# A change to a kernel

A Trainium2 kernel in Tile for eight cores. Each change is traced through the code before it is run; then its result is given, and at the end why.

## The inputs

From the reference program:

~~~python
D_MODEL = 1024
BATCH = 1
SEQ = 1024
DEPTH = 2
CHUNK = 64
N_META = 16
N_MIXERS = 2
EPS = 1e-6
GLA_HEADS = 4
GLA_KEY = D_MODEL // 2
GLA_DK = GLA_KEY // GLA_HEADS
GLA_DV = D_MODEL // GLA_HEADS
GLA_GATE_RANK = 16
GLA_TAU = 16.0
GLA_IN = 2 * GLA_KEY + 2 * D_MODEL
ATT_HEADS = 8
ATT_HEAD_DIM = D_MODEL // ATT_HEADS
KV_LATENT = 256
IDX_HEADS = 8
IDX_DIM = 64
TOPK_MAX = 256
Q_BLOCK = 128
DSA_IN = ATT_HEADS * ATT_HEAD_DIM + KV_LATENT + IDX_HEADS * IDX_DIM + IDX_DIM + IDX_HEADS
REL_BUCKETS = 32
REL_MAX_DIST = 128
D_FF = -(-(8 * D_MODEL) // (3 * 256)) * 256
N_GLA = (DEPTH + 1) // 2
N_DSA = DEPTH // 2
kernel_name = "hybrid_gla_dsa_streaming_trunk"
_drawn_inputs = setup_float32
def setup_float32(seed: int = 0) -> dict:
    key = jax.random.key(0)
    ks = jax.random.split(key, 20)
    nrm = lambda k, shape, fan_in: jax.random.normal(k, shape, jnp.float32) * fan_in ** -0.5
    gain = lambda k, shape: 1.0 + 0.05 * jax.random.normal(k, shape, jnp.float32)
    return {
        "x": jax.random.normal(ks[0], (BATCH, SEQ, D_MODEL), jnp.float32),
        "meta": jax.random.normal(ks[1], (N_META, D_MODEL), jnp.float32),
        "norm_mix": gain(ks[2], (DEPTH, D_MODEL)),
        "norm_ffn": gain(ks[3], (DEPTH, D_MODEL)),
        "norm_final": gain(ks[4], (D_MODEL,)),
        "gla_w_in": nrm(ks[5], (N_GLA, D_MODEL, GLA_IN), D_MODEL),
        "gla_w_a1": nrm(ks[6], (N_GLA, D_MODEL, GLA_GATE_RANK), D_MODEL),
        "gla_w_a2": nrm(ks[7], (N_GLA, GLA_GATE_RANK, GLA_KEY), GLA_GATE_RANK),
        "gla_b_a": 0.1 * jax.random.normal(ks[8], (N_GLA, GLA_KEY), jnp.float32),
        "gla_g_out": gain(ks[9], (N_GLA, D_MODEL)),
        "gla_w_out": nrm(ks[10], (N_GLA, D_MODEL, D_MODEL), D_MODEL),
        "dsa_w_in": nrm(ks[11], (N_DSA, D_MODEL, DSA_IN), D_MODEL),
        "dsa_g_kv": gain(ks[12], (N_DSA, KV_LATENT)),
        "dsa_w_uk": nrm(ks[13], (N_DSA, ATT_HEADS, KV_LATENT, ATT_HEAD_DIM), KV_LATENT),
        "dsa_w_uv": nrm(ks[14], (N_DSA, ATT_HEADS, KV_LATENT, ATT_HEAD_DIM), KV_LATENT),
        "dsa_w_out": nrm(ks[15], (N_DSA, ATT_HEADS * ATT_HEAD_DIM, D_MODEL), ATT_HEADS * ATT_HEAD_DIM),
        "rel_bias": 0.5 * jax.random.normal(ks[16], (REL_BUCKETS, ATT_HEADS), jnp.float32),
        "ffn_w_in": nrm(ks[17], (DEPTH, D_MODEL, 2 * D_FF), D_MODEL),
        "ffn_w_out": nrm(ks[18], (DEPTH, D_FF, D_MODEL), D_FF),
    }
def setup_float32(seed=0):
    import zlib
    import numpy as np
    out = dict(_drawn_inputs(seed))
    spreads = {}
    factors = {'dsa_g_kv': 6.639}
    for name, (base, spread) in spreads.items():
        noise = np.random.default_rng([zlib.crc32(name.encode()), seed]).standard_normal(out[name].shape)
        drawn = base * np.exp(spread * noise) if base else spread * noise
        out[name] = __import__('jax').numpy.asarray(drawn.astype(out[name].dtype))
    for name, factor in factors.items():
        out[name] = (out[name] * factor).astype(out[name].dtype)
    return out
def setup_inputs():
    return {k: jnp.asarray(v).astype(jnp.bfloat16) for k, v in setup_float32(0).items()}
~~~

## The kernel

This version passes the check below. Parts that the changes do not touch are left out, as marked.

~~~python
import ml_dtypes
import numpy as np
import concourse.bass as bass
import concourse.tile as tile
from concourse import mybir
F32 = mybir.dt.float32
F32R = mybir.dt.float32r
BF = mybir.dt.bfloat16
F16 = mybir.dt.float16
AF = mybir.ActivationFunctionType
ALU = mybir.AluOpType
AX = mybir.AxisListType
D = 1024
FF = 2816
EPS = 1e-6
NR = 11
BIG = 1.0e18
GROUPS = [list(range(8))]
LNEXP = "natural_log_exp_and_others"
def input_shard_spec():
    q = ("core_a", "core_b")
    return {
        "gla_w_a2": (None, None, q),
        "gla_b_a": (None, q),
        "gla_g_out": (None, q),
    }
def _rel_bucket(rel):
    nb, max_exact = 16, 8
    n = np.abs(rel)
    nf = np.maximum(n, 1).astype(np.float32)
    edges = [8, 12, 16, 23, 32, 46, 64, 91]
    large = np.zeros(n.shape, np.int64) + max_exact - 1
    for e in edges:
        large = large + (n >= e)
    large = np.minimum(large, nb - 1)
    return np.where(rel > 0, nb, 0) + np.where(n < max_exact, n, large)
# ... lines 37 to 44 left out
    per = np.zeros((8, 128, 4), np.float32)
# ... lines 46 to 54 left out
def kernel(tc, ins, outs):
    nc = tc.nc
    V, S, G, T, Y = nc.vector, nc.scalar, nc.gpsimd, nc.tensor, nc.sync
    pack, per, kcv, oh = _constants()
# ... lines 59 to 70 left out
    with contextlib.ExitStack() as top:
# ... lines 72 to 74 left out
        dram = top.enter_context(tc.tile_pool(name="dram", bufs=1, space=bass.MemoryType.DRAM))
        def ctile(shape, dt, name):
            return cst.tile(shape, dt, name=name)
        def act_set(name):
            tc.keep_in_program_order(S.preload_act_table_set(name))
        S.preload_act_table_set(LNEXP)
        def refine(pool, y, m, shape, tg):
            t = pool.tile(shape, F32, name="nt" + tg)
            V.tensor_tensor(t[:], y, y, ALU.mult)
            V.scalar_tensor_tensor(t[:], t[:], -0.5, m, ALU.mult, ALU.mult)
            V.scalar_tensor_tensor(y, t[:], 1.5, y, ALU.add, ALU.mult)
# ... lines 86 to 89 left out
        identb = ctile([128, 128], BF, "identb")
        identh = ctile([128, 128], F16, "identh")
        jb = ctile([128, 128], BF, "jb")
        onesf = ctile([128, 128], F32, "onesf")
# ... lines 94 to 102 left out
        hT = wk.tile([128, 8, 2, 66], F32, name="hT")
        with contextlib.ExitStack() as st:
# ... lines 105 to 107 left out
            xr = pa.tile([128, 4, D], BF, name="xr")
            mr = pa.tile([16, D], BF, name="mr")
# ... lines 110 to 113 left out
            gv = pa.tile([34, 128], BF, name="gv")
# ... lines 115 to 118 left out
            wkv = pa.tile([128, 8, 400], BF, name="wkv")
# ... lines 120 to 127 left out
            wa2 = pa.tile([17, 128], F32, name="wa2")
            G.dma_start(out=wa2[0:16, :], in_=ins["gla_w_a2"][0])
            G.dma_start(out=wa2[16:17, :], in_=ins["gla_b_a"][:, :])
            wq = pa.tile([128, 8, 128], BF, name="wq")
            wr = pa.tile([128, 8, 256], BF, name="wr")
# ... lines 133 to 135 left out
            gob = pa.tile([128, 256], BF, name="gob")
            Y.dma_start(out=gob[:], in_=ins["gla_g_out"][0:1, :].to_broadcast([128, 256]))
            xo = pa.tile([128, D], BF, name="xo")
            mo = pa.tile([2, D], BF, name="mo")
# ... lines 140 to 142 left out
            wgo = cst.tile([128, 8, D], BF, name="wgo", tag="wo")
            Y.dma_start(out=wgo[:], in_=ins["gla_w_out"][0].rearrange("(k p) c -> p k c", p=128))
            V.tensor_copy(identb[:], ident)
            V.tensor_copy(identh[:], ident)
            V.tensor_copy(jb[:], jmat)
            st.enter_context(tc.manual_schedule(engines={mybir.EngineType.PE, mybir.EngineType.Activation}))
            gps = ps.tile([128, 34], BF, name="gps", tag="m", bufs=2)
            T.transpose(gps[:], gv[:], identb[0:34, 0:34])
            V.tensor_copy(gT[:, 0:34], gps[:])
            hh = pa.tile([128, 8, 528], BF, name="hh")
            hl = pa.tile([128, 8, 528], BF, name="hl")
            kvp = [ps.tile([128, 400], F32, name=f"kvp{t}", tag=f"kv{t}") for t in range(4)]
            def kv_mm(ko):
                for src in (hh, hl):
                    for t in range(4):
                        T.matmul(
                            kvp[t][:],
                            src[:, ko, t * 128 : (t + 1) * 128],
                            wkv[:, ko, :],
                            start=ko == 0 and src is hh,
                            stop=ko == 7 and src is hl,
                        )
            ss = pa.tile([128, 5], F32, name="ss")
            V.memset(ss[:], 1.0)
            def square(t):
                n, src = (128, xr[:, t, :]) if t < 4 else (16, mr[:])
                junk = pa2.tile([128, D], F32, name="junk", tag="junk")
                S.activation(junk[0:n, :], src, AF.Square, accum_out=ss[0:n, t : t + 1])
            for ko in range(8):
                tp = ps.tile([128, 528], BF, name="tp", tag="a", bufs=2)
# ... lines 173 to 183 left out
            ms = pa.tile([128, 5], F32, name="ms")
            rs = pa.tile([128, 5], F32, name="rs")
            rs2 = pa.tile([128, 5], F32, name="rs2")
            rs2n = pa.tile([128, 5], F32, name="rs2n")
            V.tensor_scalar(ms[:], ss[:], 1.0 / D, EPS, ALU.mult, ALU.add)
            S.activation(rs[:], ms[:], AF.Ln)
            S.activation(rs[:], rs[:], AF.Exp, scale=-0.5)
            refine(pa, rs[:], ms[:], [128, 5], "a")
            V.tensor_tensor(rs2[:], rs[:], rs[:], ALU.mult)
            V.tensor_scalar(rs2n[:], rs2[:], 1.0 / 256.0, None, ALU.mult)
            def q_mm(qp, kos, c0, c1):
                for ko in kos:
                    for src in (hh, hl):
                        T.matmul(
                            qp,
                            wq[:, ko, :],
                            src[:, ko, c0:c1],
                            start=ko == 0 and src is hh,
                            stop=ko == 7 and src is hl,
                        )
            qp = ps.tile([128, 512], F32, name="qp", tag="m", bufs=2)
            q_mm(qp[:], range(2), 0, 512)
            t1r = pa.tile([128, 4, 16], F32, name="t1r")
            for t in range(4):
                V.tensor_scalar(t1r[:, t, :], kvp[t][:, 384:400], rs[:, t : t + 1], None, ALU.mult)
            t1 = pa.tile([17, 528], F32, name="t1")
            V.memset(t1[:], 1.0)
            t1p = ps.tile([16, 512], F32, name="t1p", tag="m", bufs=2)
# ... lines 212 to 214 left out
            vsb = pa.tile([128, 4, 256], F32, name="vsb")
# ... lines 216 to 218 left out
            zp = ps.tile([128, 512], F32, name="zp", tag="a", bufs=2)
            for t in range(4):
                T.matmul(zp[:, t * 128 : (t + 1) * 128], t1[:, t * 128 : (t + 1) * 128], wa2[:], start=True, stop=True)
            q_mm(qp[:], range(6, 8), 0, 512)
            qT = pa.tile([128, 528], F32, name="qT")
            rraw = pa.tile([128, 5, 256], F32, name="rraw")
            srg = pa.tile([128, 5, 256], F32, name="srg")
            def r_mm(t):
                n = 128 if t < 4 else 16
                o = ps.tile([128, 256], F32, name="rp", tag="m", bufs=2)
                for ko in range(8):
# ... lines 230 to 238 left out
            gsb = pa.tile([128, 512], F32, name="gsb")
            na = pa.tile([128, 512], F32, name="na")
            rcp = ps.tile([128, 512], F32, name="rcp", tag="a", bufs=2)
            ee = pa.tile([128, 4, 128], F32, name="ee")
            kd = pa.tile([128, 4, 128], F32, name="kd")
            H = [slice(0, 256), slice(256, 512)]
            for b in range(2):
                V.tensor_scalar(na[:, H[b]], zp[:, H[b]], 0.0, None, ALU.max)
                V.scalar_tensor_tensor(na[:, H[b]], zp[:, H[b]], 0.0, na[:, H[b]], ALU.min, ALU.subtract)
                S.activation(na[:, H[b]], na[:, H[b]], AF.Exp)
            V.tensor_scalar(qT[:, 0:512], qp[:], 128.0**-0.5, None, ALU.mult)
            r_mm(0)
            r_mm(1)
            r_mm(2)
            totp = ps.tile([128, 8], F32, name="totp", tag="a", bufs=2)
            for b in range(2):
                S.activation(na[:, H[b]], na[:, H[b]], AF.Ln, bias=1.0)
                V.scalar_tensor_tensor(gsb[:, H[b]], zp[:, H[b]], 0.0, na[:, H[b]], ALU.min, ALU.subtract)
                T.matmul(rcp[:, H[b]], umat, gsb[:, H[b]], start=True, stop=True)
                S.activation(
                    ee[:, 2 * b : 2 * b + 2, :].rearrange("p a b -> p (a b)"), rcp[:, H[b]], AF.Exp, scale=1.0 / 16.0
                )
                for t in (2 * b, 2 * b + 1):
                    V.tensor_tensor(kd[:, t, :], ee[:, t, :], kvp[t][:, 0:128], ALU.mult)
            for t in range(4):
                T.matmul(totp[:, 2 * t : 2 * t + 2], gsb[:, t * 128 : (t + 1) * 128], ind, start=True, stop=True)
            dec = pa.tile([128, 8], F32, name="dec")
            S.activation(dec[:], totp[:], AF.Exp, scale=1.0 / 16.0)
            cum = pa.tile([128, 8], F32, name="cum")
            kvc = [ps.tile([128, 2, 256], F32, name=f"kvc{t}", tag=f"kv{t}") for t in range(4)]
            loc = pa.tile([128, 8, 256], F32, name="loc")
            sfin = pa.tile([128, 257], F32, name="sfin")
            for c in range(8):
                p0 = (c % 2) * 64
                kvo = kvc[2 * (c % 2) + c // 4][:, (c // 2) % 2, :]
                T.matmul(kvo, kd[p0 : p0 + 64, c // 2, :], vsb[p0 : p0 + 64, c // 2, :], start=True, stop=True)
                if c == 0:
                    V.tensor_copy(loc[:, 0, :], kvo)
                    V.tensor_copy(cum[:, 0:1], dec[:, 0:1])
                else:
                    o = loc[:, c, :] if c < 7 else sfin[:, 0:256]
                    V.scalar_tensor_tensor(o, loc[:, c - 1, :], dec[:, c : c + 1], kvo, ALU.mult, ALU.add)
                    V.tensor_tensor(cum[:, c : c + 1], cum[:, c - 1 : c], dec[:, c : c + 1], ALU.mult)
            V.tensor_copy(sfin[:, 256:257], cum[:, 7:8])
            sall = pa.tile([128, 8, 257], F32, name="sall")
# ... lines 284 to 286 left out
            kvm = ps.tile([16, 400], F32, name="kvm", tag="m", bufs=2)
# ... lines 288 to 292 left out
            vm = pa.tile([16, 400], F32, name="vm")
# ... lines 294 to 296 left out
            qpm = ps.tile([128, 16], F32, name="qpm", tag="a", bufs=2)
            q_mm(qpm[:], range(8), 512, 528)
            V.tensor_scalar(qT[:, 512:528], qpm[:], 128.0**-0.5, None, ALU.mult)
            t1m = ps.tile([16, 16], F32, name="t1m", tag="a", bufs=2)
            T.transpose(t1m[:], vm[:, 384:400], ident[0:16, 0:16])
            V.tensor_copy(t1[0:16, 512:528], t1m[:])
            zm = ps.tile([16, 128], F32, name="zm", tag="a", bufs=2)
            T.matmul(zm[:], t1[:, 512:528], wa2[:], start=True, stop=True)
            nm = pa.tile([16, 128], F32, name="nm")
            gm = pa.tile([16, 128], F32, name="gm")
            V.tensor_scalar(nm[:], zm[:], 0.0, None, ALU.max)
            V.scalar_tensor_tensor(nm[:], zm[:], 0.0, nm[:], ALU.min, ALU.subtract)
            S.activation(nm[:], nm[:], AF.Exp)
            S.activation(nm[:], nm[:], AF.Ln, bias=1.0)
            V.scalar_tensor_tensor(gm[:], zm[:], 0.0, nm[:], ALU.min, ALU.subtract)
            r_mm(3)
            rcm = ps.tile([16, 128], F32, name="rcm", tag="a", bufs=2)
            T.matmul(rcm[:], umat[0:16, 0:16], gm[:], start=True, stop=True)
            kdm = pa.tile([16, 128], F32, name="kdm")
            S.activation(kdm[:], rcm[:], AF.Exp, scale=1.0 / 16.0)
            V.tensor_tensor(kdm[:], kdm[:], vm[:, 0:128], ALU.mult)
            r_mm(4)
            smp = ps.tile([128, 256], F32, name="smp", tag="a", bufs=2)
            T.matmul(smp[:], kdm[:], vm[:, 128:384], start=True, stop=True)
            smeta = pa.tile([128, 256], F32, name="smeta")
            V.tensor_copy(smeta[:], smp[:])
# ... lines 323 to 328 left out
            cb = pa.tile([128, 1], F32, name="cb")
            sin = pa.tile([128, 256], F32, name="sin")
            comb = pa.tile([128, 8, 2, 2, 66], F16, name="comb")
            oss = pa.tile([128, 5], F32, name="oss")
            om = pa.tile([128, 5], F32, name="om")
            oy = pa.tile([128, 5], F32, name="oy")
            ot = pa.tile([128, 5], F32, name="ot")
            ojk = pa.tile([128, 256], F32, name="ojk")
            def head_square(o, t, n):
                S.activation(ojk[0:n, :], o, AF.Square, accum_out=oss[0:n, t : t + 1])
            def head_scale(t0, t1, n):
                m, y, q = om[0:n, t0:t1], oy[0:n, t0:t1], ot[0:n, t0:t1]
                for t in range(t0, t1):
                    V.tensor_scalar(
                        om[0:n, t : t + 1], oss[0:n, t : t + 1], rs2n[0:n, t : t + 1], EPS, ALU.mult, ALU.add
                    )
                S.activation(y, m, AF.Ln)
                S.activation(y, y, AF.Exp, scale=-0.5)
                V.tensor_tensor(q, y, y, ALU.mult)
                V.tensor_tensor(y, y, rs[0:n, t0:t1], ALU.mult)
                V.scalar_tensor_tensor(q, q, -0.5, m, ALU.mult, ALU.mult)
                V.scalar_tensor_tensor(y, q, 1.5, y, ALU.add, ALU.mult)
            def head_gate(o, t, n):
                f = pa2.tile([128, 256], F32, name="ogf", tag="ogf", bufs=3)
                g2 = pa2.tile([128, 2, 256], F16, name="ogh", tag="ogh", bufs=3)
                V.scalar_tensor_tensor(f[0:n, :], o, oy[0:n, t : t + 1], srg[0:n, t, :], ALU.mult, ALU.mult)
                S.copy(g2[0:n, 0, :], f[0:n, :])
                V.tensor_tensor(g2[0:n, 1, :], f[0:n, :], g2[0:n, 0, :], ALU.subtract)
                return g2
            def flip(t, n, g2):
                tpc = ps.tile([128, 4, 128], F16, name="tpc", tag="m", bufs=2)
                for a in range(2):
                    for e in range(2):
                        T.transpose(tpc[:, a * 2 + e, 0:n], g2[0:n, a, e * 128 : (e + 1) * 128], identh[0:n, 0:n])
                s0, s1, w0, w = (2 * t, 2 * t + 2, 0, 64) if n == 128 else (0, 8, 64, 2)
                V.tensor_copy(
                    comb[:, s0:s1, :, :, w0 : w0 + w].rearrange("p s a e w -> p (a e) s w"),
                    tpc[:, :, 0:n].rearrange("p q (s w) -> p q s w", w=w),
                )
            omp = ps.tile([16, 256], F32, name="omp", tag="a", bufs=2)
            T.matmul(omp[:], qT[:, 512:528], smeta[:], start=True, stop=True)
            head_square(omp[:], 4, 16)
            head_scale(4, 5, 16)
# ... lines 372 to 375 left out
            op = [ps.tile([128, 256], F32, name=f"op{t}", tag=f"kv{t}") for t in range(4)]
            V.tensor_copy(loc[:, 7, :], sfin[:, 0:256])
            for c in range(8):
                V.scalar_tensor_tensor(loc[:, c, :], sin[:], cum[:, c : c + 1], loc[:, c, :], ALU.mult, ALU.add)
                p0 = (c % 2) * 64
                T.matmul(op[c // 2][p0 : p0 + 64, :], qT[:, c * 64 : (c + 1) * 64], loc[:, c, :], start=True, stop=True)
                if c % 2:
                    head_square(op[c // 2][:], c // 2, 128)
                if c == 3:
                    head_scale(0, 2, 128)
            for k2 in range(4):
                tp = ps.tile([128, 2, 132], BF, name="tpo", tag="m", bufs=2)
                for k in range(2):
                    ko = 2 * k2 + k
                    T.transpose(tp[:, k, 0:128], xo[:, ko * 128 : (ko + 1) * 128], identb[:])
                    T.transpose(tp[:, k, 128:130], mo[:, ko * 128 : (ko + 1) * 128], identb[0:2, 0:2])
                S.copy(hT[:, 2 * k2 : 2 * k2 + 2, :, 0:64], tp[:, :, 0:128].rearrange("p k (a b) -> p k a b", a=2))
                for a in range(2):
                    S.copy(hT[:, 2 * k2 : 2 * k2 + 2, a, 64:66], tp[:, :, 128:130])
            flip(4, 16, gm2)
            ga = [head_gate(op[t][:], t, 128) for t in range(2)]
# ... lines 397 to 402 left out
            ogr = wk.tile([128, 8, 264], F16, name="ogr", tag="oh")
# ... lines 404 to 413 left out
        pw2 = tc.alloc_tile_pool(name="pw2", bufs=1, side="right")
        wd = pw2.tile([128, 8, 1864], BF, name="wd")
        src = ins["dsa_w_in"][0].rearrange("(k p) c -> p k c", p=128)
        wkd = pw2.tile([128, 8, 128], BF, name="wkd")
        uk = pw2.tile([128, 8, 2, 128], BF, name="uk")
        rb = pw1.tile([32, 8], BF, name="rb")
        uv = pw1.tile([128, 8, 2, 128], BF, name="uv")
        kc = pw2.tile([128, 1040], F32, name="kc")
        bias = pw1.tile([128, 8, 1040], BF, name="bias")
        ukT = pw1.tile([128, 8, 2, 128], BF, name="ukT")
        tabd = dram.tile([8, 2080], BF, name="tabd")
        def load_dsa():
            for r in range(2):
                Y.dma_start(out=wkd[:, :, r * 64 : r * 64 + 64], in_=src[:, :, 1792:1856])
            Y.dma_start(out=wd[:, :, 1280:1864], in_=src[:, :, 1280:1864])
            Y.dma_start(out=wd[:, :, 0:1280], in_=src[:, :, 0:1280])
            Y.dma_start(out=uk[:], in_=ins["dsa_w_uk"][0].rearrange("h (e p) d -> p h e d", p=128))
            Y.dma_start(out=uv[:], in_=ins["dsa_w_uv"][0].rearrange("h (e p) d -> p h e d", p=128))
            Y.dma_start(out=kc[:], in_=kc_d[0:1, :].to_broadcast([128, 1040]))
        def acc_banks(ps, nm):
            t = [ps.tile([128, 512], F32, name=f"{nm}{b}", tag=f"acc{b}") for b in range(3)]
            return t, [
                t[b][:, 0 : n * 132].rearrange("p (a w) -> p a w", a=n) for b, n in enumerate((3, 3, 2))
            ]
# ... lines 438 to 452 left out
        def norm_T(pool, ps, ps_tag, src, gcol, ntok, precise, hi_out, lo_out, tg, add=None):
            big = dict(tag="rl", bufs=3) if tg == "d" else {}
            sq = pool.tile([128, 8, ntok], F32R, name="sq" + tg, **big)
            hg = pool.tile([128, 8, ntok], F32, name="hg" + tg, **big)
            sp = ps.tile([128, ntok], F32, name="sp" + tg, tag=ps_tag, bufs=2 if ps_tag == "pj" else 1)
# ... lines 458 to 470 left out
            y = pool.tile([128, ntok], F32, name="y" + tg)
            m = pool.tile([128, ntok], F32, name="m" + tg)
            S.activation(y[:], sp[:], AF.Ln, bias=epsc[:, 0:1], scale=1.0 / D)
            S.activation(y[:], y[:], AF.Exp, scale=-0.5)
            if precise:
                V.tensor_scalar(m[:], sp[:], 1.0 / D, EPS, ALU.mult, ALU.add)
                refine(pool, y[:], m[:], [128, ntok], tg)
            yb = y[:].unsqueeze(1).to_broadcast([128, 2, ntok])
            for k2 in range(4):
                sl = slice(2 * k2, 2 * k2 + 2)
                if precise:
                    V.tensor_tensor(hg[:, sl, :], hg[:, sl, :], yb, ALU.mult)
                    S.copy(hi_out[:, sl, :], hg[:, sl, :])
                    G.tensor_tensor(lo_out[:, sl, :], hg[:, sl, :], hi_out[:, sl, :], ALU.subtract)
                else:
                    V.tensor_tensor(hi_out[:, sl, :], hg[:, sl, :], yb, ALU.mult)
        def norm_raw(pool, ps, src, add, gcol, hi, lo, tg):
            big = dict(tag="rl", bufs=3) if tg == "d" else {}
            sq = pool.tile([128, 8, 132], F32R, name="sq" + tg, **big)
            hg = pool.tile([128, 8, 132], F32, name="hg" + tg, **big)
            sp = ps.tile([128, 132], F32, name="sp" + tg, tag="sp")
            for b, (k0, k1) in enumerate(((0, 3), (3, 6), (6, 8))):
# ... lines 493 to 499 left out
                )
                S.copy(hi[:, k0:k1, :], hg[:, k0:k1, :])
                S.activation(sq[:, k0:k1, :], src[:, k0:k1, :], AF.Square)
                (G if b < 2 else V).tensor_tensor(lo[:, k0:k1, :], hg[:, k0:k1, :], hi[:, k0:k1, :], ALU.subtract)
            for k in range(8):
                T.matmul(sp[:], onesr[:], sq[:, k, :], start=k == 0, stop=k == 7)
            y = pool.tile([128, 132], F32, name="y" + tg)
            m = pool.tile([128, 132], F32, name="m" + tg)
            S.activation(y[:], sp[:], AF.Ln, bias=epsc[:, 0:1], scale=1.0 / D)
            S.activation(y[:], y[:], AF.Exp, scale=-0.5)
            V.tensor_scalar(m[:], sp[:], 1.0 / D, EPS, ALU.mult, ALU.add)
            refine(pool, y[:], m[:], [128, 132], tg)
            return y, hg
        def ffn_load(i, j, pool=ffp):
            w = pool.tile([128, 8, 2, 256], BF, name="fw", tag="fw")
            src = ins["ffn_w_in"][i].rearrange("(k p) c -> p k c", p=128)
            Y.dma_start(out=w[:, :, 0, :], in_=src[:, :, j * 256 : (j + 1) * 256])
            Y.dma_start(out=w[:, :, 1, :], in_=src[:, :, FF + j * 256 : FF + (j + 1) * 256])
            w2 = pool.tile([128, 2, D], BF, name="fw2", tag="fw2")
            Y.dma_start(
                out=w2[:], in_=ins["ffn_w_out"][i, j * 256 : (j + 1) * 256, :].rearrange("(a p) c -> p a c", p=128)
            )
            return w, w2
# ... lines 523 to 529 left out
        ) as ps:
            ohs = pc.tile([32, 2080], BF, name="ohs")
            tabs = pc.tile([8, 2080], BF, name="tabs")
            G.dma_start(out=ohs[:], in_=oh_d[:, :])
            G.dma_start(out=rb[:], in_=ins["rel_bias"][:, :])
            hh = pc.tile([128, 8, 132], BF, name="hhc")
            hl = pc.tile([128, 8, 132], F16, name="hlc")
# ... lines 537 to 540 left out
            def down(j, hi, lo):
                w2 = fl[j][1]
                for a in range(2):
                    for m in range(8):
                        b = m // 3
                        o = accCt[b][:, (m % 3) * 132 : (m % 3) * 132 + 132]
                        for src in (hi, lo):
                            T.matmul(
# ... lines 549 to 552 left out
                                stop=j == 10 and a == 1 and src is lo,
                                skip_group_check=True,
                            )
                            started.add(b)
            def tables():
                for c in range(5):
                    tb = ps.tile([8, 416], F32, name="tb", tag="sp", padded_shape=[8, 512])
                    T.matmul(tb[:], rb[:], ohs[:, c * 416 : (c + 1) * 416], start=True, stop=True)
                    V.tensor_copy(tabs[:, c * 416 : (c + 1) * 416], tb[:])
                G.dma_start(out=tabd[:], in_=tabs[:])
                for blk in range(2):
                    off = (960 - 512 * blk) - gpid * 64
                    for c0, w, d in ((0, 1024, 16), (1024, 16, 0)):
# ... lines 566 to 568 left out
                        )
                        G.dma_start(out=bias[blk * 64 : blk * 64 + 64, :, c0 : c0 + w], in_=srcb)
                for h in range(8):
                    for e in range(2):
                        tp = ps.tile([128, 128], BF, name="tpu", tag="sp")
# ... lines 574 to 576 left out
            for j in range(11):
                w = fl[j][0]
                gu = [ps.tile([128, 2, 132], F32, name=f"gu{s}", tag=f"gu{s}", bufs=2) for s in range(2)]
# ... lines 580 to 590 left out
                sg = pc2.tile([128, 2, 132], F32, name="sg", tag="sg")
                up = pc2.tile([128, 2, 132], F32, name="up", tag="up")
                V.tensor_tensor(sg[:], gu[0][:], yb, ALU.mult)
                S.activation(sg[:], sg[:], AF.Silu)
                V.tensor_tensor(up[:], gu[1][:], yb, ALU.mult)
                V.tensor_tensor(sg[:], sg[:], up[:], ALU.mult)
                ahi = pc2.tile([128, 2, 132], F16, name="ahi", tag="ahi")
                alo = pc2.tile([128, 2, 132], BF, name="alo", tag="alo")
                S.copy(ahi[:], sg[:])
                V.tensor_tensor(alo[:], sg[:], ahi[:], ALU.subtract)
                pend.append((j, ahi, alo))
                if j == 1:
                    tables()
                if len(pend) > 1:
                    down(*pend.pop(0))
            act_set(LNEXP)
            down(*pend.pop(0))
        oT = wk.tile([128, 8, 128], F16, name="oT")
        wdo = cst.tile([128, 8, D], BF, name="wdo", tag="wo")
        Y.dma_start(out=wdo[:], in_=ins["dsa_w_out"][0].rearrange("(k p) c -> p k c", p=128))
        PIECES = ((0, 512, 0, 64), (512, 512, 66, 64), (1024, 16, 64, 2))
        with contextlib.ExitStack() as st:
            pd = st.enter_context(tc.sbuf_pool(name="pd", bufs=1))
            pdr = tc.alloc_tile_pool(name="pdr", bufs=1, side="right")
            hh = pdr.tile([128, 8, 132], BF, name="hhd")
            hl = pdr.tile([128, 8, 132], F16, name="hld")
            hn = pdr.tile([128, 8, 132], F16, name="hnd")
            hv = [t[:].rearrange("p k (a b) -> p k a b", a=2)[:, :, :, 0:64] for t in (hh, hl, hn)]
            kall = pdr.tile([128, 8, 264], F16, name="kall")
            call = pd.tile([128, 8, 264], F16, name="call")
            qlat = pd.tile([128, 2, 8, 128], F16, name="qlat")
            sc = pd.tile([128, 1040], F32, name="sc")
            sc2 = pd.tile([128, 1040], F32, name="sc2")
            crow = pd.tile([128, 9, 2, 128], F16, name="crow")
            negm = pd.tile([128, 1040], F32, name="negm")
            V.tensor_scalar(negm[:], kc[:], qch, -BIG, ALU.is_gt, ALU.mult)
            pdn = contextlib.ExitStack()
            ps = pdn.enter_context(tc.psum_pool(name="psN", bufs=1))
            y, hg = norm_raw(pd, ps, hT2, accC, 8, hh, hl, "d")
            kp = ps.tile([128, 132], F32, name="kp", tag="kp")
            for i, s in enumerate((hh, hl)):
                for ko in range(8):
                    T.matmul(kp[:], wkd[:, ko, :], s[:, ko, :], start=ko == 0 and i == 0, stop=ko == 7 and i == 1)
            ks = pd.tile([128, 2, 132], F16, name="ks")
            ky = pd.tile([128, 132], F32, name="ky")
            V.tensor_tensor(ky[:], kp[:], y[:], ALU.mult)
            S.copy(ks[:, 0, :], ky[:])
            V.tensor_tensor(ks[:, 1, :], ky[:], ks[:, 0, :], ALU.subtract)
            with tc.collective(replica_groups=GROUPS, shared_outs=[kall[:]], sems=1) as cc:
# ... lines 640 to 652 left out
            ):
                qa = pd.tile([128, 4, 128], F16, name="qa")
                qb = pd.tile([128, 4, 128], F16, name="qb")
                yq = y[:].rearrange("p (a b) -> p a b", a=2)[:, :, 0:64]
                def idx_q(j):
                    qp = ps.tile([128, 2, 64], F32, name="qpi", tag="pj", bufs=2)
# ... lines 659 to 667 left out
                    qf = pd.tile([128, 2, 64], F32, name="qf", tag="qf", bufs=2)
                    V.tensor_tensor(qf[:], qp[:], yq, ALU.mult)
                    qpf = qf[:].rearrange("p a b -> p (a b)")
                    S.copy(qa[0:64, j, :], qpf[0:64, :])
                    S.copy(qb[64:128, j, :], qpf[64:128, :])
                    V.tensor_tensor(qa[64:128, j, :], qpf[0:64, :], qa[0:64, j, :], ALU.subtract)
                    V.tensor_tensor(qb[0:64, j, :], qpf[64:128, :], qb[64:128, j, :], ALU.subtract)
                idx_q(0)
                cpz = ps.tile([128, 2, 132], F32, name="cpz", tag="sc", bufs=2, padded_shape=[128, 2, 768])
# ... lines 677 to 685 left out
                csq = pd.tile([128, 2, 132], F32R, name="csq")
                S.activation(csq[:], cpz[:], AF.Square)
                idx_q(1)
                cps = ps.tile([128, 132], F32, name="cps", tag="pj", bufs=2)
                for e in range(2):
                    T.matmul(cps[:], onesr[:], csq[:, e, :], start=e == 0, stop=e == 1)
                cy = pd.tile([128, 132], F32, name="cy")
                S.activation(cy[:], cps[:], AF.Ln, bias=epsc[:, 0:1], scale=1.0 / 256.0)
                S.activation(cy[:], cy[:], AF.Exp, scale=-0.5)
                cs = pd.tile([128, 2, 132], F16, name="cs")
                for e in range(2):
# ... lines 697 to 706 left out
                wp = ps.tile([128, 8], F32, name="wp", tag="pj", bufs=2)
# ... lines 708 to 717 left out
                ws = pd.tile([128, 8], F32, name="ws")
                V.tensor_scalar(ws[:], wp[:], 8.0**-0.5 * 0.125 * 2.0**-40, None, ALU.mult)
                kv5 = kall[:].rearrange("p r (a w) -> p r a w", a=2)
                for h in range(8):
                    spp = ps.tile([128, 1040], F32, name="spp", tag="sc", bufs=2, padded_shape=[128, 1536])
                    j = h // 2
                    for c0, n, w0, ww in PIECES:
                        T.matmul(
                            spp[:, c0 : c0 + n],
                            (qa, qb)[h % 2][:, j, :],
                            kv5[:, :, 0, w0 : w0 + ww],
                            start=True,
                            stop=False,
                        )
                        T.matmul(
# ... lines 733 to 735 left out
                            start=False,
                            stop=True,
                        )
                    rl = pd.tile([128, 1040], F32, name="rl", tag="rl", bufs=3)
                    S.activation(rl[:], spp[:], AF.Relu)
                    if h == 0:
                        G.tensor_scalar(sc2[:], rl[:], ws[:, 0:1], None, ALU.mult)
                        G.tensor_tensor(negm[:], negm[:], sc2[:], ALU.add)
                    elif h == 1:
                        V.tensor_scalar(sc[:], rl[:], ws[:, 1:2], None, ALU.mult)
                    else:
                        V.scalar_tensor_tensor(sc[:], rl[:], ws[:, h : h + 1], sc[:], ALU.mult, ALU.add)
                cv5 = call[:].rearrange("p r (e w) -> p r e w", e=2)
                us = pd.tile([128, 1040], F16, name="us")
                lo0 = pd.tile([128, 1], F32, name="lo0")
                hi0 = pd.tile([128, 1], F32, name="hi0")
                inv = pd.tile([128, 1], F32, name="inv")
                off = pd.tile([128, 1], F32, name="off")
                lj = pd.tile([128, 1040], F32, name="lj", tag="rl", bufs=3)
                V.tensor_tensor_reduce(lj[:], sc[:], sc2[:], 1.0, 3.0e38, ALU.add, ALU.min, accum_out=lo0[:])
                V.tensor_tensor_reduce(sc[:], sc[:], negm[:], 1.0, -3.0e38, ALU.add, ALU.max, accum_out=hi0[:])
                V.tensor_tensor(inv[:], hi0[:], lo0[:], ALU.subtract)
                V.tensor_scalar(inv[:], inv[:], 1.0e-20, 4.0, ALU.max, ALU.mult)
                V.reciprocal(inv[:], inv[:])
                V.scalar_tensor_tensor(off[:], lo0[:], -1.0, inv[:], ALU.mult, ALU.mult)
                def scale_scores():
                    S.activation(us[:], sc[:], AF.Relu, bias=off[:, 0:1], scale=inv[:, 0:1])
                qs = pd.tile([128, 8, 128], F16, name="qs")
                for h in range(8):
                    qp = ps.tile([128, 2, 64], F32, name="qpa", tag="pj", bufs=2)
                    for ko in range(8):
                        T.matmul(
                            qp[:], wd[:, ko, h * 128 : (h + 1) * 128], hv[2][:, ko], start=ko == 0, stop=ko == 7
                        )
                    S.copy(qs[:, h, :], qp[:].rearrange("p a b -> p (a b)"))
                    if h == 7:
                        scale_scores()
                for h in range(8):
                    qp = ps.tile([128, 2, 128], F32, name="qpl", tag="pj", bufs=2)
                    for e in range(2):
                        T.matmul(qp[:, e, :], ukT[:, h, e, :], qs[:, h, :], start=True, stop=True)
                    S.activation(qlat[:, :, h, :], qp[:], AF.Copy, scale=128.0**-0.5)
                pdr.release()
                pw2.release()
                pl = st.enter_context(tc.sbuf_pool(name="pl", bufs=1, side="right", reuse_waits="tile"))
                lg = pl.tile([128, 8, 1040], F32, name="lg")
                mid = [pd.tile([128, 3], F32, name=f"mid{i}") for i in range(2)]
                V.memset(mid[0][:, 0:1], 0.125)
                cnt = pd.tile([128, 1], F32, name="cnt")
                cj = pd.tile([128, 1040], F16, name="cj")
                for i in range(NR):
                    m, m2 = mid[i % 2], mid[(i + 1) % 2]
                    step = 0.25 * 0.5 ** (i + 2)
                    G.tensor_scalar(m[:, 1:2], m[:, 0:1], -step, None, ALU.add)
                    G.tensor_scalar(m[:, 2:3], m[:, 0:1], step, None, ALU.add)
                    V.tensor_scalar(cj[:], us[:], m[:, 0:1], -255.5, ALU.is_ge, ALU.add, accum_out=cnt[:])
                    V.tensor_scalar(m2[:, 0:1], cnt[:], m[:, 1:2], m[:, 2:3], ALU.max, ALU.min)
                hib = pd.tile([128, 1], F32, name="hib")
                V.tensor_scalar(hib[:], mid[NR % 2][:, 0:1], step, None, ALU.add)
                above = pd.tile([128, 1040], BF, name="above")
                V.tensor_scalar(above[:], us[:], hib[:], -BIG, ALU.is_ge, ALU.mult)
                tmp = pd.tile([128, 1040], F32, name="tmp", tag="rl", bufs=3)
                V.tensor_tensor(tmp[:], above[:], sc[:], ALU.add)
                m8 = pd.tile([128, 8], F32, name="m8")
                V.max(m8[:], tmp[:])
                eq = pd.tile([128, 8], F32, name="eq")
                V.tensor_scalar(cj[:], us[:], hib[:], 0.0, ALU.is_ge, ALU.add, accum_out=cnt[:])
                V.tensor_scalar(cnt[:], cnt[:], 248.0, None, ALU.max)
                V.tensor_scalar(eq[:], io8[:], cnt[:], -2.0 * BIG, ALU.not_equal, ALU.mult)
                V.tensor_tensor(eq[:], eq[:], m8[:], ALU.add)
                thr = pd.tile([128, 1], F32, name="thr")
# ... lines 807 to 809 left out
                for h in range(8):
                    lp = ps.tile([128, 1040], F32, name="lp", tag="sc", bufs=2, padded_shape=[128, 1536])
                    for c0, n, w0, ww in PIECES:
                        for e in range(2):
                            T.matmul(
                                lp[:, c0 : c0 + n],
                                qlat[:, e, h, :],
                                cv5[:, :, e, w0 : w0 + ww],
                                start=e == 0,
                                stop=False,
                            )
                        T.matmul(lp[:, c0 : c0 + n], jb[:], bias[:, h, c0 : c0 + n], start=False, stop=True)
                    S.copy(lg[:, h, :], lp[:])
                cmeta = pd.tile([128, 2, 16], F16, name="cmeta")
                for e in range(2):
                    G.tensor_copy(cmeta[:, e, :].rearrange("p (r w) -> p r w", r=8), cv5[:, :, e, 64:66])
                for b in range(3):
                    kts = range(4 * b, min(4 * b + 4, 9))
                    n = 128 if b < 2 else 16
                    tpc = ps.tile([128, 4, 2, 128], F16, name="tpk", tag="pj", bufs=2)
                    for e in range(2):
                        if b == 2:
                            T.transpose(tpc[0:16, 0, e, :], cmeta[:, e, :], identh[:])
                            continue
                        for r in range(8):
                            p0 = (r % 2) * 64
                            T.transpose(
                                tpc[p0 : p0 + 64, r // 2, e, :], cv5[:, r, e, 66 * b : 66 * b + 64], identh[:]
                            )
                    S.copy(crow[0:n, 4 * b : 4 * b + len(kts)], tpc[0:n, 0 : len(kts)])
            with tc.psum_pool(name="psE", bufs=2) as ps, tc.sbuf_pool(name="pe2", bufs=2) as pe2, tc.manual_schedule(
                engines={mybir.EngineType.PE, mybir.EngineType.Activation}
            ):
                def soft(h):
                    mx = pe2.tile([128, 1], F32, name="mx", tag="mx")
                    V.tensor_tensor_reduce(
                        lg[:, h, :], lg[:, h, :], negm[:], 1.0, -3.0e38, ALU.add, ALU.max, accum_out=mx[:]
                    )
                    nmx = pe2.tile([128, 1], F32, name="nmx", tag="nmx")
                    G.tensor_scalar(nmx[:], mx[:], -1.0, None, ALU.mult)
                    pr = pe2.tile([128, 1040], F16, name="pr", tag="pr", bufs=3)
                    sm = pe2.tile([128, 1], F32, name="sm", tag="sm")
                    S.activation(pr[:], lg[:, h, :], AF.Exp, bias=nmx[:, 0:1], accum_out=sm[:])
                    ri = pe2.tile([128, 1], F32, name="ri", tag="ri")
                    V.reciprocal(ri[:], sm[:])
                    dg = pe2.tile([128, 128], F16, name="dgr", tag="dgr", bufs=3)
                    V.tensor_scalar(dg[:], identh[:], ri[:], None, ALU.mult)
                    return pr, dg
                def turn(h, pr, dg):
                    pts = pe2.tile([128, 9, 128], F16, name="ptS", tag="ptS")
                    for b in range(3):
                        kts = range(4 * b, min(4 * b + 4, 9))
                        pt = ps.tile([128, 4, 128], F32, name="pt", tag="pt", bufs=6)
                        n = 128 if b < 2 else 16
                        for kt in kts:
                            T.matmul(
                                pt[0:n, kt - 4 * b, :], pr[:, kt * 128 : kt * 128 + n], dg[:], start=True, stop=True
                            )
                        (V.tensor_copy if b == 0 else S.copy)(
                            pts[0:n, 4 * b : 4 * b + len(kts), :], pt[0:n, 0 : len(kts), :]
                        )
                    return pts
                def mix(h, pts):
                    up = ps.tile([128, 2, 128], F32, name="upE", tag="up", bufs=1)
                    for e in range(2):
                        for kt in range(9):
                            n = 128 if kt < 8 else 16
                            T.matmul(up[:, e, :], crow[0:n, kt, e, :], pts[0:n, kt, :], start=kt == 0, stop=kt == 8)
                    ul = pe2.tile([128, 2, 128], F16, name="ul", tag="ul")
                    S.copy(ul[:], up[:])
                    return ul
                def head(h, ul):
                    ov = ps.tile([128, 128], F32, name="ov", tag="ov", bufs=1)
                    for e in range(2):
                        T.matmul(ov[:], uv[:, h, e, :], ul[:, e, :], start=e == 0, stop=e == 1)
                    V.tensor_copy(oT[:, h, :], ov[:])
# ... lines 886 to 888 left out
                for h in range(8):
                    if h + 2 < 8:
                        s.append(soft(h + 2))
                    nxt = turn(h + 1, *s[h + 1]) if h + 1 < 8 else None
                    if h > 0:
                        head(h - 1, ul)
# ... lines 895 to 897 left out
        h3 = wk.tile([128, 8, 128], F32, name="h3", tag="oh")
        ffp2 = top.enter_context(tc.sbuf_pool(name="ffp2", bufs=3))
        fl2 = [ffn_load(1, j, ffp2 if 4 <= j < 7 else ffp) for j in range(11)]
        with contextlib.ExitStack() as st:
            pg = st.enter_context(tc.sbuf_pool(name="pg", bufs=1))
            pg2 = st.enter_context(tc.sbuf_pool(name="pg2", bufs=3))
            ps = st.enter_context(tc.psum_pool(name="psG", bufs=1))
            gnf = pg.tile([128, D], BF, name="gnf")
            Y.dma_start(out=gnf[:], in_=ins["norm_final"][:].unsqueeze(0).to_broadcast([128, D]))
            for b in range(2):
                ap = ps.tile([128, 4, 128], F32, name="apF", tag="gu0", bufs=2)
# ... lines 909 to 924 left out
            hh = pg.tile([128, 8, 128], F16, name="hhg")
            norm_T(pg, ps, "sp", h3, 24, 128, False, hh, None, "g")
            act_set("silu_and_others")
            hrow = pg.tile([128, D], F32, name="hrow")
            for b in range(2):
                tr = ps.tile([128, 512], F32, name="tr", tag="sp")
# ... lines 931 to 933 left out
            acc = ps.tile([128, 2, 512], F32, name="accG")
            def down2(j, act):
                w2 = fl2[j][1]
                for a in range(2):
                    for n in range(2):
                        T.matmul(
                            acc[:, n, :],
                            act[:, a, :],
                            w2[:, a, n * 512 : (n + 1) * 512],
                            start=j == 0 and a == 0,
                            stop=j == 10 and a == 1,
                        )
            pend = []
            for j in range(11):
                w = fl2[j][0]
                gu = [ps.tile([128, 2, 128], F32, name=f"gv{s}", tag=f"gu{s}", bufs=2) for s in range(2)]
# ... lines 950 to 959 left out
                sg = pg2.tile([128, 2, 128], F32, name="sgg", tag="sgg")
                S.activation(sg[:], gu[0][:], AF.Silu)
                act = pg2.tile([128, 2, 128], BF, name="act", tag="act")
                V.tensor_tensor(act[:], sg[:], gu[1][:], ALU.mult)
                pend.append((j, act))
                if len(pend) > 1:
                    down2(*pend.pop(0))
            act_set(LNEXP)
            down2(*pend.pop(0))
            V.tensor_tensor(hrow[:], hrow[:], acc[:].rearrange("p a b -> p (a b)"), ALU.add)
            fsq = pg.tile([128, D], F32, name="fsq")
            fs = pg.tile([128, 1], F32, name="fs")
            S.activation(fsq[:], hrow[:], AF.Square, accum_out=fs[:])
            fy = pg.tile([128, 1], F32, name="fy")
            S.activation(fy[:], fs[:], AF.Ln, bias=epsc[:, 0:1], scale=1.0 / D)
            S.activation(fy[:], fy[:], AF.Exp, scale=-0.5)
            ob = pg.tile([128, D], BF, name="ob")
            V.scalar_tensor_tensor(ob[:], hrow[:], fy[:], gnf[:], ALU.mult, ALU.mult)
            oall = pg.tile([128, 8, D], BF, name="oall")
# ... lines 979 to 987 left out
~~~

## The check

Each version is built for the chip and then run in the instruction-level simulator with its race detector on. The run must end, and the outputs must be finite and agree with the reference within bounds. A version can fail by a data race, a semaphore race, a deadlock, NaN or inf, wrong values, a read of memory that it has not written, or a refusal by the build. The simulator fills memory that was never written with NaN and refuses most reads of bytes that still belong to an earlier tile. Tile gives a tile its slot at its first write; tiles of one tag take their slots in the order in which the code first writes them, while other ready work may be reordered; a deadlock over slots is found when the kernel is built. The race detector takes semaphore waits and drains, with what follows from them, as order. Queue order serves between TensorE's matmuls and transposes, except in the row-tile case below; on another engine it does not order a compute instruction's write after an earlier compute instruction's read, whatever the distance. It also counts as data races, when nothing orders them, two engines on one PSUM bank and 32-partition quadrant, reads included; two matmuls from different row tiles of one tiling mode into one bank and quadrant; and two Pool instructions in which different Q7 cores both read or both write the same 16 partitions, the cores being counted from each operand's start partition. A wait on an engine's compute instruction covers its earlier compute instructions. Most reads of SBUF or PSUM bytes last written under another tensor's name are refused, padding included.

## Change 1, to the kernel above

~~~diff
--- before.py
+++ after.py
@@ -622,6 +622,7 @@
             sc = pd.tile([128, 1040], F32, name="sc")
             sc2 = pd.tile([128, 1040], F32, name="sc2")
             crow = pd.tile([128, 9, 2, 128], F16, name="crow")
+            G.memset(crow[:, 8], 0.0)
             negm = pd.tile([128, 1040], F32, name="negm")
             V.tensor_scalar(negm[:], kc[:], qch, -BIG, ALU.is_gt, ALU.mult)
             pdn = contextlib.ExitStack()
@@ -746,6 +747,23 @@
                     else:
                         V.scalar_tensor_tensor(sc[:], rl[:], ws[:, h : h + 1], sc[:], ALU.mult, ALU.add)
                 cv5 = call[:].rearrange("p r (e w) -> p r e w", e=2)
+                cmeta = pd.tile([128, 2, 16], F16, name="cmeta")
+                for e in range(2):
+                    G.tensor_copy(cmeta[:, e, :].rearrange("p (r w) -> p r w", r=8), cv5[:, :, e, 64:66])
+                for b in range(3):
+                    kts = range(4 * b, min(4 * b + 4, 9))
+                    n = 128 if b < 2 else 16
+                    tpc = ps.tile([128, 4, 2, 128], F16, name="tpk", tag="pj", bufs=2)
+                    for e in range(2):
+                        if b == 2:
+                            T.transpose(tpc[0:16, 0, e, :], cmeta[:, e, :], identh[:])
+                            continue
+                        for r in range(8):
+                            p0 = (r % 2) * 64
+                            T.transpose(
+                                tpc[p0 : p0 + 64, r // 2, e, :], cv5[:, r, e, 66 * b : 66 * b + 64], identh[:]
+                            )
+                    S.copy(crow[0:n, 4 * b : 4 * b + len(kts)], tpc[0:n, 0 : len(kts)])
                 us = pd.tile([128, 1040], F16, name="us")
                 lo0 = pd.tile([128, 1], F32, name="lo0")
                 hi0 = pd.tile([128, 1], F32, name="hi0")
@@ -779,6 +797,9 @@
                 pw2.release()
                 pl = st.enter_context(tc.sbuf_pool(name="pl", bufs=1, side="right", reuse_waits="tile"))
                 lg = pl.tile([128, 8, 1040], F32, name="lg")
+                prs = [pl.tile([128, 1152], F16, name=f"pr{i}") for i in range(3)]
+                for pr in prs:
+                    G.memset(pr[:, 1040:1152], 0.0)
                 mid = [pd.tile([128, 3], F32, name=f"mid{i}") for i in range(2)]
                 V.memset(mid[0][:, 0:1], 0.125)
                 cnt = pd.tile([128, 1], F32, name="cnt")
@@ -820,23 +841,6 @@
                             )
                         T.matmul(lp[:, c0 : c0 + n], jb[:], bias[:, h, c0 : c0 + n], start=False, stop=True)
                     S.copy(lg[:, h, :], lp[:])
-                cmeta = pd.tile([128, 2, 16], F16, name="cmeta")
-                for e in range(2):
-                    G.tensor_copy(cmeta[:, e, :].rearrange("p (r w) -> p r w", r=8), cv5[:, :, e, 64:66])
-                for b in range(3):
-                    kts = range(4 * b, min(4 * b + 4, 9))
-                    n = 128 if b < 2 else 16
-                    tpc = ps.tile([128, 4, 2, 128], F16, name="tpk", tag="pj", bufs=2)
-                    for e in range(2):
-                        if b == 2:
-                            T.transpose(tpc[0:16, 0, e, :], cmeta[:, e, :], identh[:])
-                            continue
-                        for r in range(8):
-                            p0 = (r % 2) * 64
-                            T.transpose(
-                                tpc[p0 : p0 + 64, r // 2, e, :], cv5[:, r, e, 66 * b : 66 * b + 64], identh[:]
-                            )
-                    S.copy(crow[0:n, 4 * b : 4 * b + len(kts)], tpc[0:n, 0 : len(kts)])
             with tc.psum_pool(name="psE", bufs=2) as ps, tc.sbuf_pool(name="pe2", bufs=2) as pe2, tc.manual_schedule(
                 engines={mybir.EngineType.PE, mybir.EngineType.Activation}
             ):
@@ -847,9 +851,9 @@
                     )
                     nmx = pe2.tile([128, 1], F32, name="nmx", tag="nmx")
                     G.tensor_scalar(nmx[:], mx[:], -1.0, None, ALU.mult)
-                    pr = pe2.tile([128, 1040], F16, name="pr", tag="pr", bufs=3)
+                    pr = prs[h % 3]
                     sm = pe2.tile([128, 1], F32, name="sm", tag="sm")
-                    S.activation(pr[:], lg[:, h, :], AF.Exp, bias=nmx[:, 0:1], accum_out=sm[:])
+                    S.activation(pr[:, 0:1040], lg[:, h, :], AF.Exp, bias=nmx[:, 0:1], accum_out=sm[:])
                     ri = pe2.tile([128, 1], F32, name="ri", tag="ri")
                     V.reciprocal(ri[:], sm[:])
                     dg = pe2.tile([128, 128], F16, name="dgr", tag="dgr", bufs=3)
@@ -860,21 +864,19 @@
                     for b in range(3):
                         kts = range(4 * b, min(4 * b + 4, 9))
                         pt = ps.tile([128, 4, 128], F32, name="pt", tag="pt", bufs=6)
-                        n = 128 if b < 2 else 16
                         for kt in kts:
                             T.matmul(
-                                pt[0:n, kt - 4 * b, :], pr[:, kt * 128 : kt * 128 + n], dg[:], start=True, stop=True
+                                pt[:, kt - 4 * b, :], pr[:, kt * 128 : kt * 128 + 128], dg[:], start=True, stop=True
                             )
                         (V.tensor_copy if b == 0 else S.copy)(
-                            pts[0:n, 4 * b : 4 * b + len(kts), :], pt[0:n, 0 : len(kts), :]
+                            pts[:, 4 * b : 4 * b + len(kts), :], pt[:, 0 : len(kts), :]
                         )
                     return pts
                 def mix(h, pts):
                     up = ps.tile([128, 2, 128], F32, name="upE", tag="up", bufs=1)
                     for e in range(2):
                         for kt in range(9):
-                            n = 128 if kt < 8 else 16
-                            T.matmul(up[:, e, :], crow[0:n, kt, e, :], pts[0:n, kt, :], start=kt == 0, stop=kt == 8)
+                            T.matmul(up[:, e, :], crow[:, kt, e, :], pts[:, kt, :], start=kt == 0, stop=kt == 8)
                     ul = pe2.tile([128, 2, 128], F16, name="ul", tag="ul")
                     S.copy(ul[:], up[:])
                     return ul
~~~

### Trace

1. Hunks in order.
 (a) `G.memset(crow[:, 8], 0.0)`: Pool write of key tile 8 of `crow`, all 128 partitions, SBUF pool `pd`.
 (b) The `cmeta`/`tpk`/`crow` block is inserted after the `spp` loop: it reads `call` through `cv5`, uses PSUM tag `pj` and writes `crow`.
 (c) Three tiles `prs`, [128, 1152] F16, in the right-side pool `pl`; columns 1040:1152 are zeroed on Pool.
 (d) The same block is removed from after the `lp` loop.
 (e) `soft`: `pr = prs[h % 3]`; Exp writes `pr[:, 0:1040]`; the rotating tag `pr` leaves `pe2`.
 (f) `turn`: key tile 8 uses 128 columns and 128 output partitions.
 (g) `mix`: contraction over 128 rows for every `kt`.

2. Hunk (a). `crow[:, 8]` is [128, 2, 128] F16. Pool may write SBUF. Later writes are `crow[0:n, 4*b : 4*b+len(kts)]`: b=0 covers kt 0..3, b=1 covers 4..7, both with 128 rows; b=2 covers kt 8 with rows 0..15. The memset and the ACT copy of b=2 overlap in rows 0..15. Could the zeros land after the copy? Both name the same tile, the memset comes first in code, and this is a write-after-write that Tile's dependency tracking orders. Rows 16..127 of kt 8 keep the zeros, under the name `crow`. Its first write is now on Pool at an earlier place, and its wait for the previous owner of those bytes is on phases already issued.

3. Hunk (b), data. Who writes `call` before the new place? `call` is allocated near `kall`; the line that fills it is left out. `cs`, its likely source, is built just before lines 697 to 706, and the spans left out between there and the old place are 708-717, 733-735 (inside a matmul call) and 807-809 (right after `thr` is made, where the remaining mask step belongs). The line `cv5 = call[:].rearrange(...)` already stands directly above the inserted block. Nothing printed between the new and the old place writes `call`, so the moved readers have the same writer.

4. Hunk (b), shapes. b=0, r=0: `tpc[0:64, 0, 0, :]` from `cv5[:, 0, 0, 0:64]`, [128, 64] to [64, 128]. r=1: p0=64, `tpc[64:128, 0, 0, :]`. r=7: `tpc[64:128, 3, e, :]`. b=1 uses columns 66..129. b=2: `cmeta[:, e, :]` [128, 16] to `tpc[0:16, 0, e, :]`. Each copy reads exactly what was written: 4 key tiles by 2 by 128 for b<2, and rows 0..15 of tile 0 for b=2. Inputs all start at partition 0 over 128 rows, so only one row tile takes part and no two row tiles meet in a bank.

5. Hunk (b), PSUM. One `tpk` is 4·2·128·2 = 2048 bytes, a single bank. Tag `pj` has two slots; `sc` has two of 1536·4 = 6144 bytes, six banks; the sum is 8. Order of first writes in `pj`: ..., `wp`, `tpk`0, `tpk`1, `tpk`2, `qpa`0... `tpk`2 takes the slot once the copy of `tpk`0 is done, and `qpa`0 follows `tpk`1. Each tile's reader is an ACT copy standing before the next waiting write in code.

6. Could the new place close a cycle? PE transposes wait for `call` and, for b=2, for Pool's `cmeta` copies. Those copies wait for `call` only. ACT's `crow` copies wait for PE. Later `qs` copies are followed on ACT by `scale_scores`, which waits for `off` on VectorE; `off` comes from `sc`, `sc2` and `negm`, made from Relu outputs earlier on ACT. Every edge points backward in code, and the gather of `call` does not depend on anything after the new block. That closes the slot and engine cycle for the printed lines.

7. Hunk (c), space. Released just before: `pdr` = 2112·3 + 4224 = 10560; `pw2` = 29824 + 2048 + 4096 + 4160 = 40128; together 50688 bytes. `pl` is now 33280 + 3·2304 = 40192. What is left in `pe2` is about 4608 (`ptS`) + 1024 (`ul`) + 768 (`dgr`) + a few small tiles, near 6.7 KB. `pl` plus `pe2` is about 46.9 KB, under the 50688 that stood beside the same `pd`. Moving `cmeta` within `pd` changes no size.

8. Hunk (c), reuse. The Pool memset is the first write of each `pr`, and the slot's old owners are `pw2`/`pdr` tiles. Does the Exp write into columns 0:1040, disjoint from the memset, follow the old readers? Exp needs `mx` from VectorE, which needs `lg[:, h, :]`, an ACT copy of `lp`; those PE matmuls come after `qpa` and `qpl` on PE, and a wait on an engine's compute instruction covers its earlier compute instructions. `wd`, `uk`, `hh`, `hl`, `hn` and `kall` have PE readers, `kc` a VectorE reader for `negm`. So the write is ordered even without help from the memset. In the other direction the memset waits for PE work that never waits for a later Pool instruction.

9. Pool neighbours. The Trainium skill's GPSIMD page warns that consecutive Pool instructions do not order the Q7 cores against each other. `crow`, `cmeta`, `prs` and the neighbouring `mid` writes all start at partition 0, so core k serves the same 16 partitions in each, and the write sets are distinct tiles. No pairing of different cores arises.

10. Hunk (e). `prs[h % 3]` is rewritten every third head. soft(0), soft(1) and turn(0) must precede the loop (lines partly left out). h=0: soft(2) writes `prs[2]`, turn(1) reads `prs[1]`. h=1: soft(3) writes `prs[0]`, last read by turn(0), which came earlier. h=5: soft(7) writes `prs[1]`, last read by turn(4) at h=3. Does the fixed tile lose the wait that slot rotation gave? The write-after-read stays between accesses to one tile, which Tile tracks; the PE reader is earlier in code, so ACT's wait can be met. Columns 1040:1152 are never overwritten.

11. Hunk (f). kt=8 reads `pr[:, 1024:1152]`: 16 columns from Exp and 112 zeros from the memset, all under the name `pr0..2`, end 1152 equal to the tile's width. Both operands are F16, with K=128, M=128, N=128. The output `pt[:, 0, :]` has rows 16..127 as sums of 0 times finite `dg` entries: zero. The copy reads `pt[:, 0:1, :]`, fully written, into `pts[:, 8:9, :]`; `pts` is then complete for all 9 tiles. `pt` remains one bank: 6 + 1 + 1 = 8.

12. Hunk (g). kt=8 contracts 128 rows: rows 0..15 as before, rows 16..127 contribute 0·0. `crow` zeros come from hunk (a) and `pts` zeros from hunk (f), so no NaN fill enters. No remaining use of the deleted `n` stands in `turn` or `mix`.

13. Hunk (d). The removed block's ACT copies stood after the `lg` copies; `mix` now relies on the earlier copies plus the Pool memset, both tracked on `crow`. `psE` reuses the banks of tiles, the last of them read by the `lg` and other ACT copies. Rebinding loop names `b`, `e`, `r`, `n` and `pr` disturbs no printed later use; `step` is untouched.

14. Weighing. No fault is established. The riskiest new access is the read of `pr[:, 1024:1152]` together with `crow[:, 8]` rows 16..127; `G.memset(pr[:, 1040:1152], 0.0)` and `G.memset(crow[:, 8], 0.0)` close it. A residual doubt lies in the left-out filling of `call`. The forecast is that the version passes with the same numbers.

Verdict before the run: it passes the check (chance of passing: 88 in 100).

### Result

The version passed the check.

## Why change 1 passed

A near version was refused by the build:

~~~text
ValueError: Not enough space for pool "pdr" with 10.3125 kb per partition, max_allocated=0 in MemoryType.SB. There was 6.375 kb per partition left
Pool allocated at kernel.py:685
~~~

From that version to this one (the hunks that bear on the fault; 2 others are left out):

~~~diff
--- before.py
+++ after.py
@@ -624,7 +624,4 @@
             crow = pd.tile([128, 9, 2, 128], F16, name="crow")
             G.memset(crow[:, 8], 0.0)
-            prs = [pd.tile([128, 1152], F16, name=f"pr{i}") for i in range(3)]
-            for pr in prs:
-                G.memset(pr[:, 1040:1152], 0.0)
             negm = pd.tile([128, 1040], F32, name="negm")
             V.tensor_scalar(negm[:], kc[:], qch, -BIG, ALU.is_gt, ALU.mult)
@@ -784,4 +798,7 @@
                 pl = st.enter_context(tc.sbuf_pool(name="pl", bufs=1, side="right", reuse_waits="tile"))
                 lg = pl.tile([128, 8, 1040], F32, name="lg")
+                prs = [pl.tile([128, 1152], F16, name=f"pr{i}") for i in range(3)]
+                for pr in prs:
+                    G.memset(pr[:, 1040:1152], 0.0)
                 mid = [pd.tile([128, 3], F32, name=f"mid{i}") for i in range(2)]
                 V.memset(mid[0][:, 0:1], 0.125)
~~~

The near version broke on space. `prs` needs 3 · 1152 · 2 = 6912 bytes per partition. In the near version these tiles came from `pd`, which stays allocated beside `pdr` and `pw2`, and the build stopped: pool "pdr" with 10.3125 kb, 6.375 kb left. 10.3125 kb is 10560 bytes, the sum of `hh`, `hl`, `hn` (2112 each) and `kall` (4224). The shortfall is 3.9375 kb, 4032 bytes; without the 6912 bytes in `pd`, 2880 would remain.

Here `prs` comes from `pl`, opened only after `pdr.release()` and `pw2.release()`, so the tiles take bytes those pools gave back. The rule, that a pool must fit beside every pool still open, comes from the message.

The data also holds. `G.memset(pr[:, 1040:1152], 0.0)` zeroes the columns that the 128-wide `pr[:, kt * 128 : kt * 128 + 128]` reads for kt = 8, and Exp writes only `pr[:, 0:1040]`. `G.memset(crow[:, 8], 0.0)` zeroes rows 16 to 127, which the three `S.copy(crow[0:n, ...` leave alone in tile 8.

The `cmeta`/`tpk` block also differs between the two versions; the message does not concern it.

On a chip. No chip run of this version is shown, and a pass in the simulator leaves that open.

The trace in hindsight. Step 7 decided it: it set `pl` at 40192 bytes and `pl` plus `pe2` near 46.9 KB against 50688 released. Recounted, `pdr` 10560 and `pw2` 29824 + 2048 + 4096 + 4160 = 40128 are right, and 10560 agrees with the message.

Step 8's "a VectorE reader for `negm`" stands: the printed line `V.tensor_scalar(negm[:], kc[:], qch, -BIG, ALU.is_gt, ALU.mult)` is that reader of `kc`.

Step 5 is false in "Each tile's reader is an ACT copy": `wp`, which it lists in tag `pj`, is read on VectorE by `V.tensor_scalar(ws[:], wp[:], ...`. That read also stands in code before the first write of `tpk`0, so the slot order it argues for still holds. 

Steps 3, 6 and 10 rested partly on left-out lines: the filling of `call` and the first calls of `soft` and `turn`. The pass settles those for the simulator.

To carry over. When a tile gains columns or becomes long-lived, check which pool it comes from and which other pools are still open beside that one, and check that every padded column or row a widened matmul reads was zeroed under its own tile.
